# A change to a kernel

A Trainium2 kernel in Tile. Each change is traced through the code before it is run; then its result is given, and at the end why.

## The inputs

From the reference program:

~~~python
D_MODEL = 1024
BATCH = 1
SEQ = 512
DEPTH = 2
CHUNK = 64
D_MIX = D_MODEL
A_WIDTH = D_MIX // 4
A_HEADS = 4
A_HEAD_DIM = A_WIDTH // A_HEADS
A_BLOCK = 128
POOL_WINDOWS = (2, 4, 8, 16)
B_WIDTH = D_MIX // 4
B_GROUP_DIM = B_WIDTH // len(POOL_WINDOWS)
C_WIDTH = D_MIX - A_WIDTH - B_WIDTH
C_HEADS = 8
C_HEAD_DIM = C_WIDTH // C_HEADS
ROPE_BASE = 10000.0
IN_COLS = 2 * A_WIDTH + B_WIDTH + 4 * C_WIDTH
D_FF = ((8 * D_MODEL // 3 + 127) // 128) * 128
CONV_WIDTH = 3
EPS = 1e-6
kernel_name = "hybrid_gmlp_pool_retention_convffn"
_drawn_inputs = setup_inputs
def setup_inputs(seed: int = 0) -> dict:
    key = jax.random.key(seed)
    ks = jax.random.split(key, 20)
    f32 = jnp.float32
    nrm = lambda k, shape, s: jax.random.normal(k, shape, f32) * s
    return {
        "x": jax.random.normal(ks[0], (BATCH, SEQ, D_MODEL), f32),
        "norm1_g": 1.0 + nrm(ks[1], (DEPTH, D_MODEL), 0.05),
        "w_in": nrm(ks[2], (DEPTH, D_MODEL, IN_COLS), D_MODEL ** -0.5),
        "a_vnorm_g": 1.0 + nrm(ks[3], (DEPTH, A_WIDTH), 0.05),
        "a_ws": nrm(ks[4], (DEPTH, A_HEADS, A_BLOCK, A_BLOCK), 0.5 * A_BLOCK ** -0.5),
        "a_bs": 1.0 + nrm(ks[5], (DEPTH, A_HEADS, A_BLOCK), 0.1),
        "b_w": nrm(ks[6], (DEPTH, len(POOL_WINDOWS), B_GROUP_DIM, B_GROUP_DIM), B_GROUP_DIM ** -0.5),
        "b_scale": 1.0 + nrm(ks[7], (DEPTH, B_WIDTH), 0.1),
        "c_norm_g": 1.0 + nrm(ks[8], (DEPTH, C_WIDTH), 0.05),
        "w_out": nrm(ks[9], (DEPTH, D_MIX, D_MODEL), D_MIX ** -0.5),
        "norm2_g": 1.0 + nrm(ks[10], (DEPTH, D_MODEL), 0.05),
        "w_up": nrm(ks[11], (DEPTH, D_MODEL, 2 * D_FF), D_MODEL ** -0.5),
        "conv_w": nrm(ks[12], (DEPTH, CONV_WIDTH, 2 * D_FF), CONV_WIDTH ** -0.5),
        "conv_b": nrm(ks[13], (DEPTH, 2 * D_FF), 0.02),
        "w_down": nrm(ks[14], (DEPTH, D_FF, D_MODEL), D_FF ** -0.5),
        "final_g": 1.0 + nrm(ks[15], (D_MODEL,), 0.05),
    }
def setup_inputs(seed=0):
    import zlib
    import numpy as np
    out = dict(_drawn_inputs(seed))
    spreads = {}
    factors = {'a_vnorm_g': 6.905, 'conv_b': 3.031, 'c_norm_g': 2.773}
    for name, (base, spread) in spreads.items():
        noise = np.random.default_rng([zlib.crc32(name.encode()), seed]).standard_normal(out[name].shape)
        drawn = base * np.exp(spread * noise) if base else spread * noise
        out[name] = __import__('jax').numpy.asarray(drawn.astype(out[name].dtype))
    for name, factor in factors.items():
        out[name] = (out[name] * factor).astype(out[name].dtype)
    return out
~~~

## The kernel

This version passes the check below. Lines that stand in the diff are not repeated here, as marked.

~~~python
from contextlib import ExitStack
import numpy as np
import concourse.bass as bass
import concourse.tile as tile
from concourse import mybir
from concourse._compat import with_exitstack
from concourse.masks import make_identity
F32 = mybir.dt.float32
F32R = mybir.dt.float32r
AF = mybir.ActivationFunctionType
ALU = mybir.AluOpType
AX = mybir.AxisListType
P = 128
D = 1024
T = 512
DEPTH = 2
KT = D // P
NT = T // P
AW = 256
CW = 512
HEADS = 8
DH = 64
CHUNK = 64
DFF = 2816
FT = DFF // P
NHALF = 2
FH = FT // NHALF
WINS = (2, 4, 8, 16)
EPS = 1e-6
C_N1, C_N2, C_VG, C_BS, C_CG, C_CW, C_CB = 0, 8, 16, 18, 20, 24, 24 + 3 * 2 * FT
LC = C_CB + 2 * FT
C_FG = DEPTH * LC
# ... lines 33 to 38 stand in the diff
        self.w = wflat
        self.raw_pool = ctx.enter_context(tc.tile_pool(name="wraw", bufs=5))
        self.hi_pool = ctx.enter_context(tc.tile_pool(name="whi", bufs=LOOK + 2))
        self.lo_pool = ctx.enter_context(tc.tile_pool(name="wlo", bufs=LOOK + 2))
        self.n = DEPTH * SLOTS_PER_LAYER
        self.next = 0
        self.slots = {}
    def first(self, load_x):
        nc = self.nc
        for s in range(4):
            raw = self.raw_pool.tile([P, 2, T], F32, tag="raw", name=f"wr{s}")
            hi = self.hi_pool.tile([P, 2, T], F32R, tag="hi", name=f"wh{s}")
            lo = self.lo_pool.tile([P, 2, T], F32R, tag="lo", name=f"wl{s}")
            for i in range(2):
                r = raw[:, i]
                nc.sync.dma_start(out=r, in_=self.w[s, :, i * T : (i + 1) * T])
                load_x(2 * s + i)
                nc.scalar.copy(hi[:, i], r)
                nc.vector.tensor_tensor(out=lo[:, i], in0=r, in1=hi[:, i].bitcast(F32), op=ALU.subtract)
            self.slots[s] = tuple(t.rearrange("p a (b c) -> p (a b) c", c=P) for t in (hi, lo))
        self.next = 4
    def _emit(self, s):
        nc = self.nc
        src = self.raw_pool.tile([P, KT, P], F32, tag="raw", name=f"wr{s}")
        nc.sync.dma_start(out=src, in_=self.w[s].rearrange("p (k c) -> p k c", k=KT))
        hi = self.hi_pool.tile([P, KT, P], F32R, tag="hi", name=f"wh{s}")
        lo = self.lo_pool.tile([P, KT, P], F32R, tag="lo", name=f"wl{s}")
        nc.scalar.copy(hi, src)
        nc.vector.tensor_tensor(out=lo, in0=src, in1=hi.bitcast(F32), op=ALU.subtract)
        self.slots[s] = (hi, lo)
        self.slots.pop(s - LOOK - 2, None)
    def get(self, s):
        while self.next < min(self.n, s + LOOK + 1):
            self._emit(self.next)
# ... lines 73 to 86 stand in the diff
        return up.tile([P, cols], dt, tag="u", name=name)
    def PS(name):
        return psp.tile([P, T], F32, tag="ps", name=name)
    def f(ap):
        return ap.bitcast(F32)
    def split(src, name, cols=T):
        hi = U(name + "h", F32R, cols)
        lo = U(name + "l", F32R, cols)
        nc.scalar.copy(hi, src)
        nc.vector.tensor_tensor(out=lo, in0=src, in1=f(hi), op=ALU.subtract)
        return hi, lo
    X = []
    vecs = cp.tile([P, NV], F32, name="vecs")
    ident = cp.tile([P, P], F32, name="ident")
    make_identity(nc, ident)
    ones = cp.tile([P, 1], F32, name="ones")
    nc.vector.memset(ones, 1.0)
    eps = cp.tile([P, 1], F32, name="eps")
    nc.vector.memset(eps, EPS)
    selt = cp.tile([P, 2], F32, name="selt")
# ... lines 107 to 124 stand in the diff
            self.name, self.col = name, col
            self.h, self.l = [], []
            self.s = None
        def feed(self, k, parts=True):
            n = f"{self.name}_{k}"
            if parts:
                g = vecs[:, self.col + k : self.col + k + 1]
                hi = U(n + "h", F32R)
                lo = U(n + "l", F32R)
                nc.scalar.activation(out=hi, in_=X[k], func=AF.Identity, scale=g)
                nc.vector.scalar_tensor_tensor(out=lo, in0=X[k], scalar=g, in1=f(hi), op0=ALU.mult, op1=ALU.subtract)
                self.h.append(hi)
                self.l.append(lo)
            sq = U(n + "q")
            nc.scalar.activation(out=sq, in_=X[k], func=AF.Square)
            if k == 0:
                self.s = sq
            elif k == KT - 1:
                self.last = sq
            else:
                nc.vector.tensor_tensor(out=self.s, in0=self.s, in1=sq, op=ALU.add)
        def stats(self):
            n = self.name
            ss = PS(n + "ss")
            for b in range(NT):
                bs = slice(b * P, (b + 1) * P)
                nc.tensor.matmul(ss[:, b : b + 1], self.s[:, bs], ones, start=True, stop=False)
                nc.tensor.matmul(ss[:, b : b + 1], self.last[:, bs], ones, start=False, stop=True)
            self.tok = rsqrt(ss[:, :NT], NT, 1.0 / D, n)
        def spread(self, copy=True):
            n = self.name
            rb = PS(n + "rb")
            for b in range(NT):
                nc.tensor.matmul(
                    rb[:, b * P : (b + 1) * P],
                    self.tok[:, b : b + 1].to_broadcast([P, P]),
                    ident,
                    start=True,
                    stop=True,
                )
            self.bc = rb
            if copy:
                self.bc = U(n + "bc")
                nc.scalar.copy(self.bc, rb)
    def mm3(ps, wt, k, xh, xl, first, last):
        hi, lo = wt
        nc.tensor.matmul(ps, hi[:, k, :], xh, start=first, stop=False)
        nc.tensor.matmul(ps, hi[:, k, :], xl, start=False, stop=False)
        nc.tensor.matmul(ps, lo[:, k, :], xh, start=False, stop=last)
    def proj(name, s, hs, ls, order=range(KT)):
        wt = W.get(s)
        ps = PS(name)
        order = list(order)
        for i, k in enumerate(order):
            mm3(ps, wt, k, hs[k], ls[k], i == 0, i == KT - 1)
        return ps
    def token_proj(name, s0, nslots, ncols, hs, ls):
        per = D // ncols
        pack = T // ncols
        full = [PS(f"{name}{b}") for b in range(NT // pack)]
        banks = [full[b // pack][:, (b % pack) * ncols : (b % pack + 1) * ncols] for b in range(NT)]
        for i in range(nslots):
            hi, lo = W.get(s0 + i)
            hi = hi.rearrange("p k c -> p (k c)").rearrange("p (k c) -> p k c", c=ncols)
            lo = lo.rearrange("p k c -> p (k c)").rearrange("p (k c) -> p k c", c=ncols)
            for kk in range(per):
                k = i * per + kk
                for b in range(NT):
                    o = banks[b]
                    bs = slice(b * P, (b + 1) * P)
                    nc.tensor.matmul(o, hs[k][:, bs], hi[:, kk, :], start=k == 0 and b % pack == 0, stop=False)
                    nc.tensor.matmul(o, hs[k][:, bs], lo[:, kk, :], start=False, stop=False)
                    nc.tensor.matmul(o, ls[k][:, bs], hi[:, kk, :], start=False, stop=k == KT - 1 and b % pack == pack - 1)
        return banks
    def mixing(l, nm, nxt):
        base = l * SLOTS_PER_LAYER
        vc = l * LC
        hs, ls = nm.h, nm.l
        def col(c):
            return vecs[:, vc + c : vc + c + 1]
        wst = lp.tile([P, 4, P], F32, tag="wst", name=f"wst{l}")
        nc.gpsimd.dma_start(out=wst, in_=ws_t[l])
        nc.gpsimd.memset(wst[CHUNK:P, :, 0:CHUNK], 0.0)
        bit = lp.tile([P, 2, P], F32, tag="bit", name=f"bit{l}")
        nc.gpsimd.dma_start(out=bit, in_=bias_t[l])
        bwt = lp.tile([P, 2, P], F32, tag="bwt", name=f"bwt{l}")
        nc.gpsimd.dma_start(out=bwt, in_=bw[l])
        cosr, sinr = U(f"cos{l}"), U(f"sin{l}")
        nc.gpsimd.dma_start(out=cosr, in_=rope[0])
        nc.gpsimd.dma_start(out=sinr, in_=rope[1])
        vb = token_proj(f"v{l}_", base, 4, CW, hs, ls)
# ... lines 216 to 224 stand in the diff
            for b in bs:
                mu = sp.tile([P, HEADS], F32, tag="mu", name=f"mu{l}_{b}")
                mus.append(mu)
                nc.vector.reduce_sum(mu, V[b].rearrange("p (h e) -> p h e", h=HEADS), axis=AX.X)
            for b, mu in zip(bs, mus):
                nc.vector.tensor_scalar(out=mu, in0=mu, scalar1=1.0 / DH, scalar2=None, op0=ALU.mult)
            for b, mu in zip(bs, mus):
                v3 = V[b].rearrange("p (h e) -> p h e", h=HEADS)
                nc.vector.tensor_tensor(
# ... lines 234 to 240 stand in the diff
            for i in range(4):
                j = i ^ 1
                nc.scalar.copy(w[32 * i : 32 * i + 32], ps[32 * j : 32 * j + 32])
            nc.vector.tensor_tensor(out=w, in0=w, in1=sinr, op=ALU.mult)
            nc.vector.tensor_tensor(out=t, in0=t, in1=w, op=ALU.add)
            return t
# ... lines 247 to 253 stand in the diff
                nc.vector.tensor_tensor(out=sinr, in0=sinr, in1=nm.bc, op=ALU.mult)
                v_begin()
            t = rotated(f"rq{l}_{p}", ps)
            qs = [qsp.tile([P, 2, T], F32R, tag="qs", name=f"qs{l}_{p}_{o}") for o in range(2)]
            for o in range(2):
                a, b = halves[o], halves[1 - o]
                nc.scalar.copy(qs[o][a, 0], t[a])
                nc.vector.tensor_tensor(out=qs[o][a, 1], in0=t[a], in1=f(qs[o])[a, 0], op=ALU.subtract)
                nc.gpsimd.dma_start(out=f(qs[o])[b], in_=f(qs[o])[a])
# ... lines 263 to 269 stand in the diff
                nc.scalar.copy(ks[a], t[a])
                nc.vector.tensor_tensor(out=ks[b], in0=t[a], in1=f(ks)[a], op=ALU.subtract)
                stacks[2 * p + o] = qs[o], ks
        stacks = {}
        S = {}
        y_sb = {}
# ... lines 276 to 283 stand in the diff
                n = 0
                for j, t0, w, o in blocks:
                    js = slice(j * P, (j + 1) * P)
# ... lines 287 to 331 stand in the diff
            for b in range(NT):
                for o in range(2):
                    nc.tensor.matmul(
                        rb[o * DH : o * DH + DH, b * P : (b + 1) * P],
                        r[:, 2 * b + o : 2 * b + o + 1].to_broadcast([P, DH]),
                        ident,
                        start=True,
                        stop=True,
                    )
            y = y_sb.pop(p)
            nc.vector.scalar_tensor_tensor(out=y, in0=y, scalar=col(C_CG + p), in1=rb, op0=ALU.mult, op1=ALU.mult)
            g = yn.pop(p)
            nc.vector.tensor_tensor(out=g, in0=g, in1=y, op=ALU.mult)
# ... lines 345 to 357 stand in the diff
                nc.gpsimd.memset(t[:, :PAD], 0.0)
                return t
# ... lines 360 to 384 stand in the diff
            nc.tensor.matmul(mp, bwt[:, i, :], pooled, start=True, stop=True)
            yb = U(f"yb{l}_{i}")
# ... lines 387 to 393 stand in the diff
                v = U(f"va{l}_{b}", F32, AW)
                nc.scalar.activation(out=v, in_=ab[b], func=AF.Gelu_apprx_tanh, scale=nm.tok[:, b : b + 1])
                junk = U(f"vj{l}_{b}", F32, AW)
                nc.scalar.activation(out=junk, in_=v, func=AF.Square, accum_out=sv[:, b : b + 1])
                va.append(v)
            rv = rsqrt(sv, NT, 1.0 / AW, f"rv{l}")
            for b in range(NT):
                nc.vector.tensor_scalar(out=va[b], in0=va[b], scalar1=rv[:, b : b + 1], scalar2=None, op0=ALU.mult)
            return va
        def spatial(va):
            gp = [PS(f"sg{l}_{i}") for i in range(2)]
            for b in range(NT):
                for h in range(4):
                    nc.tensor.matmul(
                        gp[h // 2][(h % 2) * DH : (h % 2) * DH + DH, b * P : (b + 1) * P],
                        va[b][:, h * DH : (h + 1) * DH],
                        wst[:, h, :],
                        start=True,
                        stop=True,
                    )
            res = []
            for i in range(2):
                o = U(f"sgo{l}_{i}")
                nc.vector.scalar_tensor_tensor(
                    out=o.rearrange("p (b t) -> p b t", b=NT),
                    in0=gp[i].rearrange("p (b t) -> p b t", b=NT),
                    scalar=col(C_VG + i),
                    in1=bit[:, i, :].unsqueeze(1).to_broadcast([P, NT, P]),
                    op0=ALU.mult,
                    op1=ALU.add,
                )
# ... lines 425 to 484 stand in the diff
                banks[m] = PS(f"o{l}_{m}")
            wt = W.get(base + 22 + m)
            for i in range(a, b):
                k = order[i]
                mm3(banks[m], wt, k, ch[k], cl[k], i == 0, i == KT - 1)
        oproj(0, 0, KT - 2)
        oproj(1, 0, KT - 2)
        for m in range(KT):
            oproj(m, KT - 2 if m < 2 else 0, KT)
            ps = banks[m]
            nc.vector.tensor_tensor(out=X[m], in0=X[m], in1=ps, op=ALU.add)
            nxt.feed(m)
    def ffn(l, nm, nxt, parts):
        base = l * SLOTS_PER_LAYER + 30
        vc = l * LC
        hs, ls = nm.h, nm.l
        s = base
        up_ps = [proj(f"up{l}_0_0", s, hs, ls)]
        nm.stats()
        up_ps.append(proj(f"up{l}_0_1", s + 1, hs, ls))
        nm.spread()
        for hf in range(NHALF):
            G = []
            for j in range(hf * FH, hf * FH + FH):
                c2 = []
                for which in range(2):
                    n = f"{l}_{j}_{which}"
                    ps = up_ps.pop(0) if up_ps else proj("up" + n, s, hs, ls)
                    s += 1
                    t = which * FT + j
                    w = [vecs[:, vc + C_CW + i * 2 * FT + t : vc + C_CW + i * 2 * FT + t + 1] for i in range(3)]
                    u = U("uu" + n)
                    nc.vector.tensor_tensor(out=u, in0=ps, in1=nm.bc, op=ALU.mult)
                    c = U("cc" + n)
                    nc.scalar.activation(
                        out=c, in_=u, func=AF.Identity, scale=w[2], bias=vecs[:, vc + C_CB + t : vc + C_CB + t + 1]
                    )
                    for d in (1, 2):
                        nc.vector.scalar_tensor_tensor(
                            out=c[:, d:], in0=u[:, : T - d], scalar=w[2 - d], in1=c[:, d:], op0=ALU.mult, op1=ALU.add
                        )
                    if which == 0:
                        nc.scalar.activation(out=c, in_=c, func=AF.Silu)
                    c2.append(c)
                nc.vector.tensor_tensor(out=c2[0], in0=c2[0], in1=c2[1], op=ALU.mult)
                G.append(split(c2[0], f"G{l}_{j}"))
            if hf == NHALF - 1:
                warm = sp.tile([P, 1], F32, tag="warm", name=f"warm{l}")
                nc.scalar.activation(out=warm, in_=eps, func=AF.Sqrt)
            for m in range(KT):
                ps = PS(f"dn{l}_{hf}_{m}")
                for k in range(FH):
                    i = m * FH + k
                    mm3(ps, W.get(s + i // KT), i % KT, G[k][0], G[k][1], k == 0, k == FH - 1)
                nc.vector.tensor_tensor(out=X[m], in0=X[m], in1=ps, op=ALU.add)
                if hf == NHALF - 1:
                    nxt.feed(m, parts)
            s += FH
    nm = Norm("n1_0", C_N1)
    nc.scalar.dma_start(out=vecs, in_=vec)
    def load_x(k):
        xt = cp.tile([P, T], F32, name=f"x{k}")
        nc.sync.dma_start(out=xt, in_=xT[k])
        X.append(xt)
        nm.feed(k)
    W.first(load_x)
    for l in range(DEPTH):
        n2 = Norm(f"n2_{l}", l * LC + C_N2)
        mixing(l, nm, n2)
        last = l == DEPTH - 1
        nm = Norm(f"n1_{l + 1}", C_FG if last else (l + 1) * LC + C_N1)
        ffn(l, n2, nm, not last)
    xg = []
    for k in range(2):
        xg.append(U(f"xg{k}"))
        nc.scalar.activation(out=xg[k], in_=X[k], func=AF.Identity, scale=vecs[:, C_FG + k : C_FG + k + 1])
    nm.stats()
    nm.spread(copy=False)
    rb = nm.bc
    bc = U("fbc")
    nc.scalar.copy(bc, rb)
    for k in reversed(range(KT)):
        o = U(f"fin{k}")
        if k < 2:
            nc.gpsimd.tensor_tensor(out=o, in0=xg[k], in1=bc, op=ALU.mult)
        else:
            nc.vector.scalar_tensor_tensor(
                out=o, in0=X[k], scalar=vecs[:, C_FG + k : C_FG + k + 1], in1=rb, op0=ALU.mult, op1=ALU.mult
            )
        nc.sync.dma_start(out=out[k], in_=o)
def _tables():
    f = np.float32
    half = DH // 2
    inv = f(10000.0) ** (-np.arange(half, dtype=f) / f(half))
    ang = (np.arange(T, dtype=f)[:, None] * inv[None, :]).astype(f)
    c, s = np.cos(ang).T, np.sin(ang).T
# ... lines 581 to 590 stand in the diff
            w = WINS[2 * i + p // DH]
            cnt[p, i, :16] = 1.0 / np.minimum(np.arange(16) + 1, w)
            cnt[p, i, 16] = 1.0 / w
# ... lines 594 to 600 stand in the diff
        n = len(idx)
        return w[:, idx].reshape(-1, P, n).transpose(1, 0, 2)
    r = np.arange
    for l in range(DEPTH):
# ... lines 605 to 616 stand in the diff
                slots += [cols(w_up[l], which * DFF + j * P + r(P)).reshape(P, D) for which in range(2)]
            d = w_down[l][hf * FH * P : (hf + 1) * FH * P]
            d = d.reshape(FH, P, KT, P).transpose(1, 2, 0, 3).reshape(P, FH, D)
            slots += [d[:, i] for i in range(FH)]
    return np.stack(slots)
def kernel(**inputs):
    import concourse.bacc as _bacc
    from concourse.bass_utils import run_bass_kernel_spmd as _run
    a = {k: np.asarray(v) for k, v in inputs.items()}
    def c(v):
        return v.reshape(-1, P).T
    vec = []
    for l in range(DEPTH):
# ... lines 630 to 636 stand in the diff
        o = (g % 2) * DH
        bw[:, o : o + DH, g // 2, o : o + DH] = a["b_w"][:, g]
    arrays = {
        "xT": a["x"][0].T.reshape(KT, P, T),
        "wflat": _pack_weights(a["w_in"], a["w_out"], a["w_up"], a["w_down"]),
        "vec": np.concatenate(vec, axis=1),
        "ws_t": a["a_ws"].transpose(0, 3, 1, 2),
        "bias_t": bias_t,
# ... lines 645 to 650 stand in the diff
    nc = _bacc.Bacc("TRN2", target_bir_lowering=False, num_devices=1)
    feed, args = {}, []
    for name, v in arrays.items():
        v = np.ascontiguousarray(v)
        feed[f"in_{name}_dram"] = v
        args.append(nc.dram_tensor(f"in_{name}_dram", v.shape, mybir.dt.from_np(v.dtype), kind="ExternalInput").ap())
    args.append(nc.dram_tensor("out_0_dram", (KT, P, T), F32, kind="ExternalOutput").ap())
    with tile.TileContext(nc) as tc:
        trunk(tc, *args)
    r = _run(nc, [feed], core_ids=[0])
    y = r.results[0]["out_0_dram"]
    return np.ascontiguousarray(y.reshape(D, T).T)[None]
~~~

## The check

Each version is built for the chip and then run in the instruction-level simulator with its race detector on. The run must end, and the outputs must be finite and agree with the reference within bounds. A version can fail by a data race, a semaphore race, a deadlock, NaN or inf, wrong values, a read of memory that it has not written, or a refusal by the build. The simulator fills memory that was never written with NaN and refuses most reads of bytes that still belong to an earlier tile. Tile gives a tile its slot at its first write; tiles of one tag take their slots in the order in which the code first writes them, while other ready work may be reordered; a deadlock over slots is found when the kernel is built. The race detector takes semaphore waits and drains, with what follows from them, as order. Queue order serves between TensorE's matmuls and transposes, except in the row-tile case below; on another engine it does not order a compute instruction's write after an earlier compute instruction's read, whatever the distance. It also counts as data races, when nothing orders them, two engines on one PSUM bank and 32-partition quadrant, reads included; two matmuls from different row tiles of one tiling mode into one bank and quadrant; and two Pool instructions in which different Q7 cores both read or both write the same 16 partitions, the cores being counted from each operand's start partition. A wait on an engine's compute instruction covers its earlier compute instructions. Most reads of SBUF or PSUM bytes last written under another tensor's name are refused, padding included.

## Change 1, to the kernel above

~~~diff
--- before.py
+++ after.py
@@ -33,6 +33,15 @@
 NV = C_FG + KT
 SLOTS_PER_LAYER = 96
 LOOK = 3
+MIX = (
+    "Q0 K0 G0 v01 Q1 s0 v23 K1 s1 G1 y0 Q2 s2 y1 K2 s3 B0 y2 Q3 s4 y3 K3 s5 y4 r01 A s6 y5 m0 c0 G2 s7 y6 c1 G3 y7 B1 "
+    "a U0 r23 U1 m1 c2 c3"
+).split()
+WIDE = {"A": 2}
+SLOT = {}
+for _n in MIX:
+    if _n[0] in "QKGBUA":
+        SLOT[_n] = 4 + sum(WIDE.get(m, 1) for m in SLOT)
 class Weights:
     def __init__(self, tc, ctx, wflat):
         self.nc = tc.nc
@@ -73,14 +82,15 @@
             self.next += 1
         return self.slots[s]
 @with_exitstack
-def trunk(ctx: ExitStack, tc: tile.TileContext, xT, wflat, vec, ws_t, bias_t, bw, rope, dmask, cnt, sel, out):
+def trunk(ctx: ExitStack, tc: tile.TileContext, xT, wflat, vec, ws_t, bias_t, bw, rope, dmask, vdec, geps, cnt, sel, out):
     nc = tc.nc
     cp = ctx.enter_context(tc.tile_pool(name="const", bufs=1))
     lp = ctx.enter_context(tc.tile_pool(name="layer", bufs=1))
-    up = ctx.enter_context(tc.tile_pool(name="units", bufs=45))
+    up = ctx.enter_context(tc.tile_pool(name="units", bufs=37))
     pp = ctx.enter_context(tc.tile_pool(name="padded", bufs=4))
     sp = ctx.enter_context(tc.tile_pool(name="small", bufs=4))
     qsp = ctx.enter_context(tc.tile_pool(name="qs", bufs=4))
+    vvp = ctx.enter_context(tc.tile_pool(name="vv", bufs=4))
     psp = ctx.enter_context(tc.tile_pool(name="ps", bufs=8, space=bass.MemoryType.PSUM))
     W = Weights(tc, ctx, wflat)
     def U(name, dt=F32, cols=T):
@@ -107,18 +117,30 @@
     nc.gpsimd.dma_start(out=selt, in_=sel)
     cntt = cp.tile([P, 2, 17], F32, name="cntt")
     nc.gpsimd.dma_start(out=cntt, in_=cnt)
-    dmp = ctx.enter_context(tc.tile_pool(name="dm", bufs=3))
-    def rsqrt(src, n, scale, name):
+    dmt = cp.tile([P, HEADS, P], F32, name="dmt")
+    nc.gpsimd.dma_start(out=dmt, in_=dmask)
+    dect = cp.tile([P, NT, HEADS], F32, name="dect")
+    nc.gpsimd.dma_start(out=dect, in_=vdec)
+    epst = cp.tile([P, 4, NT, 2], F32, name="epst")
+    nc.gpsimd.dma_start(out=epst, in_=geps)
+    def rsqrt(src, n, scale, name, eps_t=None):
         m = sp.tile([P, n], F32, tag="rm", name=name + "m")
-        nc.vector.tensor_scalar(out=m, in0=src, scalar1=scale, scalar2=EPS, op0=ALU.mult, op1=ALU.add)
         r0 = sp.tile([P, n], F32, tag="r0", name=name + "a")
-        nc.scalar.activation(out=r0, in_=src, func=AF.Sqrt, scale=scale, bias=eps)
+        if eps_t is None:
+            nc.vector.tensor_scalar(
+                out=m, in0=src, scalar1=-0.5 * scale, scalar2=-0.5 * EPS, op0=ALU.mult, op1=ALU.add
+            )
+            nc.scalar.activation(out=r0, in_=src, func=AF.Sqrt, scale=scale, bias=eps)
+        else:
+            nc.vector.scalar_tensor_tensor(
+                out=m, in0=src, scalar=-0.5 * scale, in1=eps_t, op0=ALU.mult, op1=ALU.subtract
+            )
+            nc.scalar.activation(out=r0, in_=m, func=AF.Sqrt, scale=-2.0)
         nc.vector.reciprocal(r0, r0)
         nc.vector.tensor_tensor(out=m, in0=m, in1=r0, op=ALU.mult)
         nc.vector.tensor_tensor(out=m, in0=m, in1=r0, op=ALU.mult)
-        nc.vector.tensor_scalar(out=m, in0=m, scalar1=-0.5, scalar2=1.5, op0=ALU.mult, op1=ALU.add)
         r = sp.tile([P, n], F32, tag="rr", name=name + "r")
-        nc.vector.tensor_tensor(out=r, in0=r0, in1=m, op=ALU.mult)
+        nc.vector.scalar_tensor_tensor(out=r, in0=m, scalar=1.5, in1=r0, op0=ALU.add, op1=ALU.mult)
         return r
     class Norm:
         def __init__(self, name, col):
@@ -216,9 +238,18 @@
         nm.stats()
         V = []
         def v_begin():
+            gt = sp.tile([P, NT, HEADS], F32, tag="gt", name=f"gt{l}", bufs=1)
+            nc.vector.tensor_tensor(
+                out=gt, in0=dect, in1=nm.tok.unsqueeze(2).to_broadcast([P, NT, HEADS]), op=ALU.mult
+            )
             for b in range(NT):
                 vf = U(f"vf{l}_{b}")
-                nc.scalar.activation(out=vf, in_=vb[b], func=AF.Identity, scale=nm.tok[:, b : b + 1])
+                nc.vector.tensor_tensor(
+                    out=vf.rearrange("p (h e) -> p h e", h=HEADS),
+                    in0=vb[b].rearrange("p (h e) -> p h e", h=HEADS),
+                    in1=gt[:, b, :].unsqueeze(2).to_broadcast([P, HEADS, DH]),
+                    op=ALU.mult,
+                )
                 V.append(vf)
         def v_center(bs):
             mus = []
@@ -234,7 +265,11 @@
                     out=v3, in0=v3, in1=mu.unsqueeze(2).to_broadcast([P, HEADS, DH]), op=ALU.subtract
                 )
             for b in bs:
-                V[b] = split(V[b], f"V{l}_{b}")
+                vv = vvp.tile([P, HEADS, 2, DH], F32R, tag="vv", name=f"vv{l}_{b}")
+                v3 = V[b].rearrange("p (h e) -> p h e", h=HEADS)
+                nc.scalar.copy(vv[:, :, 0], v3)
+                nc.vector.tensor_tensor(out=vv[:, :, 1], in0=v3, in1=f(vv)[:, :, 0], op=ALU.subtract)
+                V[b] = vv
         def rotated(name, ps):
             t, w = U(name + "t"), U(name + "w")
             nc.vector.tensor_tensor(out=t, in0=ps, in1=cosr, op=ALU.mult)
@@ -247,7 +282,7 @@
         halves = (slice(0, DH), slice(DH, P))
         QS = {}
         def q(p):
-            ps = proj(f"q{l}_{p}", base + 4 + 3 * p, hs, ls)
+            ps = proj(f"q{l}_{p}", base + SLOT[f"Q{p}"], hs, ls)
             if p == 0:
                 nm.spread()
                 nc.vector.tensor_tensor(out=cosr, in0=cosr, in1=nm.bc, op=ALU.mult)
@@ -263,7 +298,7 @@
             QS[p] = qs
         def k(p):
             qs = QS.pop(p)
-            t = rotated(f"rk{l}_{p}", proj(f"k{l}_{p}", base + 5 + 3 * p, hs, ls))
+            t = rotated(f"rk{l}_{p}", proj(f"k{l}_{p}", base + SLOT[f"K{p}"], hs, ls))
             for o in range(2):
                 a, b = halves[o], halves[1 - o]
                 ks = U(f"ks{l}_{p}_{o}", F32R)
@@ -276,8 +311,6 @@
         yn = {}
         def scores(h):
             qs, ks = stacks.pop(h)
-            dmt = dmp.tile([P, P + T], F32, tag="dm", name=f"dm{l}_{h}")
-            nc.sync.dma_start(out=dmt, in_=dmask[h])
             res = []
             for i, blocks in enumerate((((0, 0, 512, 0),), ((1, 128, 384, 0),), ((3, 256, 256, 0), (2, 256, 256, 256)))):
                 ps = PS(f"sc{l}_{h}_{i}")
@@ -287,45 +320,48 @@
                     nc.tensor.matmul(ps[:, o : o + w], ks[:, js], qs[:, 0, t0 : t0 + w], start=True, stop=False)
                     nc.tensor.matmul(ps[:, o : o + w], ks[:, js], qs[:, 1, t0 : t0 + w], start=False, stop=True)
                     n = o + w
-                sf = U(f"sf{l}_{h}_{i}", F32, n)
+                d = dmt[:, h]
                 if i < 2:
-                    nc.vector.tensor_tensor(out=sf, in0=ps[:, :n], in1=dmt[:, P : P + n], op=ALU.mult)
+                    nc.vector.tensor_tensor(out=ps[:, :P], in0=ps[:, :P], in1=d, op=ALU.mult)
                 else:
-                    nc.vector.tensor_tensor(
-                        out=sf.rearrange("p (a t) -> p a t", a=2),
-                        in0=ps.rearrange("p (a t) -> p a t", a=2),
-                        in1=bass.AP(tensor=dmt.tensor, offset=dmt.offset, ap=[dmt.ap[0], [P, 2], [1, 256]]),
-                        op=ALU.mult,
-                    )
-                res.append(split(sf, f"S{l}_{h}_{i}", n))
+                    nc.vector.memset(ps[:, :P], 0.0)
+                    dd = ps[:, P : 3 * P].rearrange("p (a t) -> p a t", a=2)
+                    nc.vector.tensor_tensor(out=dd, in0=dd, in1=d.unsqueeze(1).to_broadcast([P, 2, P]), op=ALU.mult)
+                res.append(split(ps[:, :n], f"S{l}_{h}_{i}", n))
             S[h] = res
         def ymix(h):
             s = S.pop(h)
             ps = PS(f"y{l}_{h}")
             todo = ((0, 0, 0, 512, 0), (1, 1, 128, 384, 0), (2, 2, 256, 256, 256), (3, 2, 256, 256, 0))
-            cs = slice(h * DH, (h + 1) * DH)
             for j, i, t0, w, o in todo:
                 sh, sl = s[i]
-                vh, vl = V[j]
-                dst = ps[:DH, t0 : t0 + w]
-                nc.tensor.matmul(dst, vh[:, cs], sh[:, o : o + w], start=j == 0, stop=False)
-                nc.tensor.matmul(dst, vh[:, cs], sl[:, o : o + w], start=False, stop=False)
-                nc.tensor.matmul(dst, vl[:, cs], sh[:, o : o + w], start=False, stop=j == 3)
+                vh = V[j][:, h].rearrange("p a e -> p (a e)")
+                nc.tensor.matmul(ps[:, t0 : t0 + w], vh, sh[:, o : o + w], start=j == 0, stop=False)
+                nc.tensor.matmul(ps[:DH, t0 : t0 + w], vh[:, :DH], sl[:, o : o + w], start=False, stop=j == 3)
             p, odd = divmod(h, 2)
             if not odd:
                 y_sb[p] = U(f"ysb{l}_{p}")
-            nc.scalar.copy(y_sb[p][odd * DH : odd * DH + DH], ps[:DH])
+            r, o = slice(odd * DH, odd * DH + DH), slice((1 - odd) * DH, (1 - odd) * DH + DH)
+            nc.scalar.copy(y_sb[p][r], ps[o])
+            nc.vector.tensor_tensor(out=y_sb[p][r], in0=y_sb[p][r], in1=ps[r], op=ALU.add)
             if odd:
                 ysq[p] = U(f"ysq{l}_{p}")
                 nc.scalar.activation(out=ysq[p], in_=y_sb[p], func=AF.Square)
         ysq = {}
         yr = {}
-        def yvar(p):
-            sq = ysq.pop(p)
-            vps = PS(f"yv{l}_{p}")
-            for b in range(NT):
-                nc.tensor.matmul(vps[:, 2 * b : 2 * b + 2], sq[:, b * P : (b + 1) * P], selt, start=True, stop=True)
-            yr[p] = rsqrt(vps[:, : 2 * NT], 2 * NT, 1.0 / DH, f"yr{l}_{p}")
+        def yvar(ps):
+            n = 2 * NT
+            vps = PS(f"yv{l}_{ps[0]}")
+            for i, p in enumerate(ps):
+                sq = ysq.pop(p)
+                for b in range(NT):
+                    o = i * n + 2 * b
+                    nc.tensor.matmul(vps[:, o : o + 2], sq[:, b * P : (b + 1) * P], selt, start=True, stop=True)
+            m = n * len(ps)
+            et = epst[:, ps[0] : ps[-1] + 1].rearrange("p a b o -> p (a b o)")
+            r = rsqrt(vps[:, :m], m, 1.0 / DH, f"yr{l}_{ps[0]}", et)
+            for i, p in enumerate(ps):
+                yr[p] = r[:, i * n : (i + 1) * n]
         def ycat(p):
             r = yr.pop(p)
             rb = PS(f"yb{l}_{p}")
@@ -345,13 +381,13 @@
             cat[4 + p] = split(g, f"c{l}_{4 + p}")
         cat = [None] * KT
         def gate(p):
-            ps = proj(f"g{l}_{p}", base + 6 + 3 * p, hs, ls)
+            ps = proj(f"g{l}_{p}", base + SLOT[f"G{p}"], hs, ls)
             g = U(f"gs{l}_{p}")
             nc.vector.tensor_tensor(out=g, in0=ps, in1=nm.bc, op=ALU.mult)
             nc.scalar.activation(out=g, in_=g, func=AF.Silu)
             yn[p] = g
         def pool(i):
-            ps = proj(f"xb{l}_{i}", base + 18 + i, hs, ls)
+            ps = proj(f"xb{l}_{i}", base + SLOT[f"B{i}"], hs, ls)
             PAD = 16
             def padded(n):
                 t = pp.tile([P, PAD + T], F32, tag="pad", name=f"{n}{l}_{i}")
@@ -360,25 +396,23 @@
             xb = padded("xbp")
             nc.vector.tensor_tensor(out=xb[:, PAD:], in0=ps, in1=nm.bc, op=ALU.mult)
             pooled = U(f"pl{l}_{i}")
-            prev, win, g = xb, 1, 0
-            while g < 2:
-                cur = padded(f"s{win}_")
-                lo = 0 if g == 0 else DH
-                nc.vector.tensor_tensor(
-                    out=cur[lo:P, PAD:], in0=prev[lo:P, PAD:], in1=prev[lo:P, PAD - win : PAD + T - win], op=ALU.add
-                )
-                win *= 2
-                if win == WINS[2 * i + g]:
-                    r = slice(g * DH, (g + 1) * DH)
+            cur, win = xb, 1
+            while win < WINS[2 * i + 1]:
+                nxt_s = padded(f"s{win}_")
+                a, b = cur[:, PAD:], cur[:, PAD - win : PAD + T - win]
+                if 2 * win < WINS[2 * i + 1]:
+                    nc.vector.tensor_tensor(out=nxt_s[:, PAD:], in0=a, in1=b, op=ALU.add)
+                else:
                     nc.vector.scalar_tensor_tensor(
-                        out=pooled[r], in0=cur[r, PAD:], scalar=cntt[r, i, 16:17], in1=xb[r, PAD:],
-                        op0=ALU.mult, op1=ALU.subtract,
+                        out=nxt_s[:, PAD:], in0=b, scalar=selt[:, 1:2], in1=a, op0=ALU.mult, op1=ALU.add
                     )
-                    e = sp.tile([P, 16], F32, tag="edge", name=f"edge{l}_{i}{g}")
-                    nc.vector.tensor_tensor(out=e[r], in0=cur[r, PAD : PAD + 16], in1=cntt[r, i, :16], op=ALU.mult)
-                    nc.vector.tensor_tensor(out=pooled[r, :16], in0=e[r], in1=xb[r, PAD : PAD + 16], op=ALU.subtract)
-                    g += 1
-                prev = cur
+                cur, win = nxt_s, 2 * win
+            nc.vector.scalar_tensor_tensor(
+                out=pooled, in0=cur[:, PAD:], scalar=cntt[:, i, 16:17], in1=xb[:, PAD:], op0=ALU.mult, op1=ALU.subtract
+            )
+            edge = sp.tile([P, 16], F32, tag="edge", name=f"edge{l}_{i}")
+            nc.vector.tensor_tensor(out=edge, in0=cur[:, PAD : PAD + 16], in1=cntt[:, i, :16], op=ALU.mult)
+            nc.vector.tensor_tensor(out=pooled[:, :16], in0=edge, in1=xb[:, PAD : PAD + 16], op=ALU.subtract)
             return pooled
         def poolmap(i, pooled):
             mp = PS(f"bm{l}_{i}")
@@ -387,7 +421,7 @@
             nc.scalar.activation(out=yb, in_=mp, func=AF.Identity, scale=col(C_BS + i))
             cat[2 + i] = split(yb, f"c{l}_{2 + i}")
         def va_begin():
-            ab = token_proj(f"va{l}_", base + 16, 2, AW, hs, ls)
+            ab = token_proj(f"va{l}_", base + SLOT["A"], 2, AW, hs, ls)
             sv = sp.tile([P, NT], F32, tag="sv", name=f"sv{l}")
             va = []
             for b in range(NT):
@@ -425,60 +459,46 @@
                 res.append(o)
             return res
         def acat(i, o):
-            ps = proj(f"u{l}_{i}", base + 20 + i, hs, ls)
+            ps = proj(f"u{l}_{i}", base + SLOT[f"U{i}"], hs, ls)
             u = U(f"us{l}_{i}")
             nc.vector.tensor_tensor(out=u, in0=ps, in1=nm.bc, op=ALU.mult)
             nc.scalar.activation(out=u, in_=u, func=AF.Gelu_apprx_tanh)
             nc.vector.tensor_tensor(out=u, in0=u, in1=o, op=ALU.mult)
             cat[i] = split(u, f"c{l}_{i}")
-        q(0)
-        k(0)
-        gate(0)
-        v_center((0, 1))
-        q(1)
-        scores(0)
-        v_center((2, 3))
-        k(1)
-        scores(1)
-        gate(1)
-        ymix(0)
-        q(2)
-        scores(2)
-        ymix(1)
-        k(2)
-        scores(3)
-        gate(2)
-        yvar(0)
-        ymix(2)
-        q(3)
-        scores(4)
-        ymix(3)
-        ycat(0)
-        k(3)
-        scores(5)
-        gate(3)
-        yvar(1)
-        ymix(4)
-        va = va_begin()
-        scores(6)
-        ymix(5)
-        ycat(1)
-        p0 = pool(0)
-        scores(7)
-        ymix(6)
-        yvar(2)
-        p1 = pool(1)
-        ymix(7)
-        ycat(2)
-        sg = spatial(va)
-        acat(0, sg[0])
-        poolmap(0, p0)
-        yvar(3)
-        acat(1, sg[1])
-        poolmap(1, p1)
-        ycat(3)
+        state = {}
+        def step(name):
+            kind, i = name[0], [int(c) for c in name[1:]]
+            if kind == "Q":
+                q(i[0])
+            elif kind == "K":
+                k(i[0])
+            elif kind == "G":
+                gate(i[0])
+            elif kind == "v":
+                v_center(i)
+            elif kind == "s":
+                scores(i[0])
+            elif kind == "y":
+                ymix(i[0])
+            elif kind == "r":
+                yvar(i)
+            elif kind == "c":
+                ycat(i[0])
+            elif kind == "A":
+                state["va"] = va_begin()
+            elif kind == "B":
+                state[i[0]] = pool(i[0])
+            elif kind == "m":
+                poolmap(i[0], state[i[0]])
+            elif kind == "a":
+                state["sg"] = spatial(state["va"])
+            elif kind == "U":
+                acat(i[0], state["sg"][i[0]])
+        for name in MIX:
+            step(name)
         ch, cl = [c[0] for c in cat], [c[1] for c in cat]
-        order = (4, 5, 6, 2, 0, 1, 3, 7)
+        place = {"c": 4, "m": 2, "U": 0}
+        order = [place[n[0]] + int(n[1]) for n in MIX if n[0] in place]
         banks = {}
         def oproj(m, a, b):
             if m not in banks:
@@ -581,10 +601,14 @@
     rope = np.stack([np.tile(c, (4, 1)), np.tile(np.concatenate([-s, s]), (2, 1))]).astype(f)
     lg = np.log1p(-np.exp2(-5.0 - np.arange(HEADS, dtype=np.float64)))
     s = np.arange(P)[:, None]
-    t = np.arange(T)[None, :]
-    ok = (s // CHUNK) <= (t // CHUNK)
-    dm = np.where(ok[None], np.exp(lg[:, None, None] * np.abs(t - s)[None]) * DH**-0.5, 0.0)
-    dmask = np.concatenate([np.zeros((HEADS, P, P)), dm], axis=2).astype(f)
+    t = np.arange(P)[None, :]
+    same = (s // CHUNK) == (t // CHUNK)
+    late = np.where(same[None], np.exp(2.0 * lg[:, None, None] * (s - t)[None]), 0.0)
+    dmask = np.where((s <= t)[None], 1.0, late).astype(f).transpose(1, 0, 2)
+    pos = (np.arange(NT)[None, :] * P + np.arange(P)[:, None]).astype(np.float64)
+    vdec = (np.exp(-lg[None, None, :] * pos[:, :, None]) * DH**-0.5).astype(f)
+    grow = 0.5 * EPS * np.exp(-2.0 * lg[None, None, :] * pos[:, :, None])
+    geps = grow.reshape(P, NT, 4, 2).transpose(0, 2, 1, 3).astype(f)
     cnt = np.zeros((P, 2, 17), f)
     for i in range(2):
         for p in range(P):
@@ -594,7 +618,7 @@
     sel = np.zeros((P, 2), f)
     sel[:DH, 0] = 1.0
     sel[DH:, 1] = 1.0
-    return rope, dmask, cnt, sel
+    return rope, dmask, vdec, geps, cnt, sel
 def _pack_weights(w_in, w_out, w_up, w_down):
     slots = []
     def cols(w, idx):
@@ -605,12 +629,13 @@
         w = w_in[l]
         v = cols(w, 1792 + r(CW))
         slots += [v[:, 2 * i : 2 * i + 2].reshape(P, D) for i in range(4)]
-        for p in range(4):
-            slots += [cols(w, b + p * P + r(P)).reshape(P, D) for b in (768, 1280, 2304)]
-        va = cols(w, AW + r(AW))
-        slots += [va[:, 4 * i : 4 * i + 4].reshape(P, D) for i in range(2)]
-        slots += [cols(w, 512 + p * P + r(P)).reshape(P, D) for p in range(2)]
-        slots += [cols(w, p * P + r(P)).reshape(P, D) for p in range(2)]
+        offs = {"Q": 768, "K": 1280, "G": 2304, "B": 512, "U": 0}
+        for n in SLOT:
+            if n == "A":
+                va = cols(w, AW + r(AW))
+                slots += [va[:, 4 * i : 4 * i + 4].reshape(P, D) for i in range(2)]
+            else:
+                slots.append(cols(w, offs[n[0]] + int(n[1]) * P + r(P)).reshape(P, D))
         slots += [cols(w_out[l], m * P + r(P)).reshape(P, D) for m in range(KT)]
         for hf in range(NHALF):
             for j in range(hf * FH, hf * FH + FH):
@@ -630,7 +655,7 @@
         vec += [c(a["norm1_g"][l]), c(a["norm2_g"][l]), c(a["a_vnorm_g"][l]), c(a["b_scale"][l]), c(a["c_norm_g"][l])]
         vec += [c(a["conv_w"][l, i]) for i in range(3)] + [c(a["conv_b"][l])]
     vec.append(c(a["final_g"]))
-    rope, dmask, cnt, sel = _tables()
+    rope, dmask, vdec, geps, cnt, sel = _tables()
     bias_t = np.repeat(a["a_bs"].reshape(DEPTH, 2, 2, 1, P), DH, axis=3).reshape(DEPTH, 2, P, P).transpose(0, 2, 1, 3)
     bw = np.zeros((DEPTH, P, 2, P), a["b_w"].dtype)
     for g in range(4):
@@ -645,6 +670,8 @@
         "bw": bw,
         "rope": rope,
         "dmask": dmask,
+        "vdec": vdec,
+        "geps": geps,
         "cnt": cnt,
         "sel": sel,
     }
~~~

### Trace

1. The diff, in order.
   - Constants: `MIX`, `WIDE` and `SLOT` set step order and weight slots.
   - `trunk`: takes `vdec` and `geps`, `units` goes from `bufs=45` to `bufs=37`, and pool `vv` (4) is added.
   - Tables: pool `dm` goes; `dmt`, `dect` and `epst` become constants. `rsqrt` gains `eps_t` and a folded Newton step.
   - `v_begin` scales by `gt`; `v_center` fills `vv` instead of two unit tiles.
   - `q`, `k`, `gate`, `pool`, `va_begin` and `acat` index by `SLOT`.
   - `scores` masks in place in PSUM. `ymix` packs V hi and lo into 128 columns. `yvar` does two pairs at once.
   - `pool` blends two windows with `selt`. The call list becomes `step`, and `order` derives from `MIX`.
   - Host: `_tables`, `_pack_weights` and `arrays` follow.

2. Weight slots. Walking `MIX`: Q0 4, K0 5, G0 6, Q1 7, K1 8, G1 9, Q2 10, K2 11, B0 12, Q3 13, K3 14, A 15 and 16, G2 17, G3 18, B1 19, U0 20, U1 21. The output projection starts at `base + 22`, so the count matches. `_pack_weights` iterates `SLOT` in the same insertion order, and A appends two slots. Through the `MIX` steps, calls to `W.get` rise with the code. `order` comes out as 2, 4, 5, 0, 1, 3, 6, 7: eight distinct entries.

3. Decay algebra. Is the factor g^(t-s) kept? V carries g^-s through `vdec`, with g^t dropped for the row. For s > t inside a chunk, `late` = exp(2·lg·(s-t)) turns g^(t-s) into g^(s-t); across chunks with s > t it is 0. The dropped g^t scales a whole head row, and `geps` scales epsilon by g^(-2t) to match. The worst `vdec` is about e^16.2, about 1.1e7, and the worst epsilon factor about e^32.4: finite in fp32. In `rsqrt`, m = -0.5·(var + eps), the root takes `scale=-2.0`, and (m·r0² + 1.5)·r0 is the Newton step. The values agree.

4. `scores`, third bank. Columns 0:128 are j=3, t 256..383, cleared by `nc.vector.memset(ps[:, :P], 0.0)`. Columns 128:256 (j=3) and 256:384 (j=2) are the two diagonals masked by `dd`; 384:512 stays whole. VectorE writes fp32 to PSUM, a 4-byte dtype that the Trainium skill's PSUM page allows, with one PSUM tensor input. ScalarE's copy and VectorE's subtraction read the same bank, and Tile orders same-bank pairs of engines. Legal.

5. `ymix`. The j=0 matmul with `start` covers 128 partitions and 512 columns, so it clears and writes everything that later matmuls accumulate onto. Partitions 0..63 receive hi·sh + hi·sl, and 64..127 receive lo·sh. For an even head, ScalarE copies 64..127 into rows 0..63 and VectorE adds `ps[0:64]`; an odd head mirrors this. All three products are summed. Both matmuls use all 128 rows, so row tiles do not differ.

6. `pool` and `yvar`. For i=1 the pad tiles are xb, s1, s2, s4, s8: five on four slots, with s1 free once s2 is computed. Lower partitions have `selt[:, 1:2]` = 0 and keep the smaller window, which is right. `epst` flattens to i·8 + 2b + o, the column order of `vps`. These hold.

7. Space. Units lose 8 × 2 KiB and `dm` 7.5 KiB; `vv` adds 16 KiB and `dmt` 4 KiB. The total falls.

8. The unit count during mixing, with 37 slots. Base: 16 tiles of `hs`/`ls`, cos, sin, bc, making 19. Before `s3`: 19, gs 2, ysb0 and ysq0, ks 3, S2 6, making 32; after it 32 - 1 + 6 = 37. `B0` then wants `pl0`, a 38th. Does that lock? The matmuls of `y2` read only S2 and `vv` and write PSUM, so they can run ahead and release six slots. Before `s7` the count is 37 again, and the `y6` matmuls release S6 the same way. At `c1`, `lo` waits for the `y7` matmuls, which need no unit tile. Mixing drains by reordering.

9. The unit count in `ffn`, unchanged code drawing on the smaller pool. `split` takes both tiles from `U`, hence tag `u`.
   - Held from the start: `hs, ls = nm.h, nm.l`, 16 tiles. Each `proj("up" + n, s, hs, ls)` reads all of them, in `hf` = 0 and again in `hf` = 1.
   - Held: `nm.bc` from `nm.spread()` with `copy=True`, 1 tile, read by each `u` in both halves.
   - Accumulated: `G.append(split(c2[0], ...))`, two tiles for each j. FH = 22 / 2 = 11, so 22 tiles.

   The down projection runs `for k in range(FH)` inside `for m in range(KT)`, so m=0 already needs `G[10]`, and `G[0]` is read until m=7. All 22 must live together with the 17: 39 tiles. The old 45 held 39 and the temporaries; 37 cannot.

10. The first trips. After j=0: 17 + 2 = 19. After j=4: 27. After j=8: 17 + 18 = 35. At j=9, `uu` makes 36 and `cc` 37; `uu` is released, 36; the second `uu` makes 37; the second `cc` needs a 38th.

11. Can reordered work free a slot here, as in step 8? The second `uu` is read only by the instructions that write the waiting `cc`. The first `cc` waits for the product with the second. `G[0..8]` are released after dn m=7, which needs `G[10]`, a later tile of the same tag. `hs`, `ls` and `nm.bc` are released after the last use in `hf` = 1; those up projections total 22, and their `uu` tiles come later in the same tag. No holder releases without a tile queued behind the blocked one, whatever the schedule.

12. Weighing. The rewritten arithmetic and the indices hold in the printed lines. The certain fault is the cut of `units` to 37, against 39 tiles that `ffn` must hold at once, reached in layer 0 at j=9. It is a cycle over slots, found while the kernel is being built, before any value is computed. The forecast is a deadlock.

Verdict before the run: it deadlocks (chance of passing: 3 in 100).

### Result

The version deadlocked.

~~~text
DeadlockException: Deadlock detected!
Tile s1_1_1_5832 (needed by I-5833, InstMemset from kernel.py::394) is waiting for a slot of tag 'pad' of pool 'padded' (bufs=4); all of that tag's slots are held by s1_1_0_5246, s2_1_0_5249, xbp1_0_5242, xbp1_1_5828.
Tile cc0_9_1_2811 (needed by I-2812, InstActivation from kernel.py::539) is waiting for a slot of tag 'u' of pool 'units' (bufs=37); all of that tag's slots are held by G0_0h_2096, G0_0l_2097, G0_1h_2176, G0_1l_2177, G0_2h_2256, G0_2l_2257, G0_3h_2336, G0_3l_2337, G0_4h_2416, G0_4l_2417, G0_5h_2496, G0_5l_2497, G0_6h_2576, G0_6l_2577, G0_7h_2656, G0_7l_2657, G0_8h_2736, G0_8l_2737, cc0_9_0_2773, n2_0_0h_1742, n2_0_0l_1743, n2_0_1h_1755, n2_0_1l_1756, n2_0_2h_1794, n2_0_2l_1795, n2_0_3h_1833, n2_0_3l_1834, n2_0_4h_1872, n2_0_4l_1873, n2_0_5h_1911, n2_0_5l_1912, n2_0_6h_1950, n2_0_6l_1951, n2_0_ [cut]
Tile wh58_2997 (needed by I-2999, InstTensorCopy from kernel.py::75) is waiting for a slot of tag 'hi' of pool 'whi' (bufs=5); all of that tag's slots are held by wh53_2822, wh54_2860, wh55_2903, wh56_2933, wh57_2965.
Tile wr63_3151 (needed by I-3152, InstDMACopy from kernel.py::72) is waiting for a slot of tag 'raw' of pool 'wraw' (bufs=5); all of that tag's slots are held by wr58_2995, wr59_3025, wr60_3057, wr61_3089, wr62_3121.
If the tiles on a line above must be live at the same time, raise bufs= for their tag or give some of them another tag.
  line 685, in kernel: with tile.TileContext(nc) as tc:
~~~

## Why change 1 failed

Another version passed the same check. Against the failing version (the hunks that bear on the fault; 4 others are left out):

~~~diff
--- before.py
+++ after.py
@@ -86,11 +86,9 @@
     nc = tc.nc
     cp = ctx.enter_context(tc.tile_pool(name="const", bufs=1))
     lp = ctx.enter_context(tc.tile_pool(name="layer", bufs=1))
-    up = ctx.enter_context(tc.tile_pool(name="units", bufs=37))
+    up = ctx.enter_context(tc.tile_pool(name="units", bufs=55))
     pp = ctx.enter_context(tc.tile_pool(name="padded", bufs=4))
     sp = ctx.enter_context(tc.tile_pool(name="small", bufs=4))
-    qsp = ctx.enter_context(tc.tile_pool(name="qs", bufs=4))
-    vvp = ctx.enter_context(tc.tile_pool(name="vv", bufs=4))
     psp = ctx.enter_context(tc.tile_pool(name="ps", bufs=8, space=bass.MemoryType.PSUM))
     W = Weights(tc, ctx, wflat)
     def U(name, dt=F32, cols=T):
~~~

The change cuts `units` from `bufs=45` to `bufs=37`, while `ffn` needs more at once. Sixteen tiles of `hs, ls = nm.h, nm.l` and one `nm.bc` serve both halves; `G.append(split(c2[0], ...))` adds two tiles for each of 11 values of `j`. Each `m` of the down projection reads every `G`, and with five weight slots here the last `m` cannot be reached before the first has read `G[10]`, so 16 + 1 + 22 = 39 tiles must be live together.

The message shows the stop at `j` = 9: `G0_0` to `G0_8` hold 18 slots, `cc0_9_0` one, and the `n2_0` tiles follow before the list is cut. With `nm.bc` and a second `uu`, that is 18 + 16 + 1 + 1 + 1 = 37, and `cc0_9_1` has none. Every holder is released only behind a later tile of the same tag. The rule is in the message: tiles of one tag live at the same time need that many `bufs`, or some of them another tag. The `hi` and `raw` lines are weight prefetch queued behind; the `pad` line, for layer 1, is likely also a consequence.

The repair's `bufs=55` cures it, being above the 39 and the temporaries; it also drops the `qs` and `vv` pools, whose tiles likely move into `units`, though those hunks are not printed. Before the change, 45 slots held the 39 and the temporaries.

On a chip. The build stops while the instructions are being ordered, so no program exists and nothing reaches a chip.

The trace in hindsight. Steps 9 to 11 decided it; 16 + 1 + 22 = 39 and the stop at `cc0_9_1` match the message. Step 5's point on row tiles stands: both `ymix` matmuls contract over 128 rows. Step 3 is false in one number: `vdec` also carries `DH**-0.5`, so its worst value is about 1.1e7 / 8, or 1.4e6; it is still finite, and the verdict does not rest on it. The result settles that mixing of layer 0 drains by reordering, as step 8 held, since the `units` holders that the message prints are all read by `ffn` of layer 0 and the tile that waits is a `cc` of it. Step 6 left the `pad` queue across layers untested; the message lists it.

To carry over. When a change shrinks a pool's `bufs`, count the tiles of that tag live together in every function that draws on it, including functions the diff leaves untouched, such as a loop that collects results before their first reader.
